# A change to a kernel

A Trainium2 kernel in Tile for eight cores. Each change is traced through the code before it is run; then its result is given, and at the end why.

## The inputs

From the reference program:

~~~python
D_MODEL = 2048
BATCH = 1
SEQ = 256
DEPTH = 2
HEAD_DIM = 128
ROPE_DIM = HEAD_DIM // 4
ROPE_THETA = 500000.0
A_Q_HEADS = 16
A_KV_HEADS = 4
IDX_HEADS = 16
IDX_DIM = 64
IDX_ROPE_DIM = IDX_DIM // 4
TOPK_MAX = 256
B_GROUPS = ((128, 1), (512, 4), (2048, 16))
B_Q_HEADS = 16
B_KV_HEADS = 4
D_FF = 4 * D_MODEL
Q_BLOCK = 128
EPS = 1e-6
N_A = DEPTH // 2
N_B = DEPTH - N_A
A_Q_W = A_Q_HEADS * HEAD_DIM
A_KV_W = A_KV_HEADS * HEAD_DIM
A_QI_W = IDX_HEADS * IDX_DIM
A_IN_W = A_Q_W + 2 * A_KV_W + A_QI_W + IDX_DIM + IDX_HEADS
A_SPLITS = (A_Q_W, A_Q_W + A_KV_W, A_Q_W + 2 * A_KV_W, A_Q_W + 2 * A_KV_W + A_QI_W,
            A_Q_W + 2 * A_KV_W + A_QI_W + IDX_DIM)
B_Q_W = len(B_GROUPS) * B_Q_HEADS * HEAD_DIM
B_KV_W = B_KV_HEADS * HEAD_DIM
B_OUT_W = B_Q_HEADS * HEAD_DIM
kernel_name = "yoco_dsa_dilated_hybrid"
_drawn_inputs = setup_float32
def setup_float32(seed: int = 0) -> dict:
    key = jax.random.key(0)
    ks = jax.random.split(key, 13)
    def w(k, shape):
        return jax.random.normal(k, shape, jnp.float32) * (shape[-2] ** -0.5)
    def gain(k, shape):
        return 1.0 + 0.01 * jax.random.normal(k, shape, jnp.float32)
    return {
        'x': jax.random.normal(ks[0], (BATCH, SEQ, D_MODEL), jnp.float32),
        'a_attn_norm': gain(ks[1], (N_A, D_MODEL)),
        'a_w_in': w(ks[2], (N_A, D_MODEL, A_IN_W)),
        'a_w_out': w(ks[3], (N_A, A_Q_W, D_MODEL)),
        'kv_norm': gain(ks[4], (D_MODEL,)),
        'w_kv': w(ks[5], (D_MODEL, 2 * B_KV_W)),
        'b_attn_norm': gain(ks[6], (N_B, D_MODEL)),
        'b_w_q': w(ks[7], (N_B, D_MODEL, B_Q_W)),
        'b_w_out': w(ks[8], (N_B, B_OUT_W, D_MODEL)),
        'mlp_norm': gain(ks[9], (DEPTH, D_MODEL)),
        'w_up': w(ks[10], (DEPTH, D_MODEL, D_FF)),
        'w_down': w(ks[11], (DEPTH, D_FF, D_MODEL)),
        'final_norm': gain(ks[12], (D_MODEL,)),
    }
def setup_float32(seed=0):
    import zlib
    import numpy as np
    out = dict(_drawn_inputs(seed))
    spreads = {}
    factors = {'kv_norm': 24.421, 'b_attn_norm': 27.425, 'mlp_norm': 4.87, 'final_norm': 34.055}
    for name, (base, spread) in spreads.items():
        noise = np.random.default_rng([zlib.crc32(name.encode()), seed]).standard_normal(out[name].shape)
        drawn = base * np.exp(spread * noise) if base else spread * noise
        out[name] = __import__('jax').numpy.asarray(drawn.astype(out[name].dtype))
    for name, factor in factors.items():
        out[name] = (out[name] * factor).astype(out[name].dtype)
    return out
def setup_inputs():
    return {k: jnp.asarray(v).astype(jnp.bfloat16) for k, v in setup_float32(0).items()}
~~~

## The kernel

This version passes the check below.

~~~python
import numpy as np
import ml_dtypes
import concourse.bass as bass
from concourse import mybir
F32 = mybir.dt.float32
F16 = mybir.dt.float16
U16 = mybir.dt.uint16
BF16 = mybir.dt.bfloat16
ACT = mybir.ActivationFunctionType
ALU = mybir.AluOpType
AX = mybir.AxisListType.X
GROUPS = [list(range(8))]
AXES = ("core_a", "core_b", "hbm")
SCALE = 128.0 ** -0.5
EPS = 1e-6
NEG = -1e30
LAG = 6
def input_shard_spec():
    return {
        "a_w_out": (None, None, AXES),
        "b_w_out": (None, None, AXES),
        "w_up": (None, None, AXES),
        "w_down": (None, AXES, None),
    }
def _rope(rot):
    inv = 500000.0 ** (-np.arange(0, rot, 2, dtype=np.float64) / rot)
    ang = np.arange(256, dtype=np.float64)[:, None] * inv[None]
    c, s = np.cos(ang), np.sin(ang)
    return np.concatenate([c, c], 1), np.concatenate([-s, s], 1)
def _consts():
    eye = np.eye(128)
    ch, sh = _rope(32)
    ci, si = _rope(16)
    tt = lambda a: a.reshape(2, 128, -1).transpose(1, 0, 2).reshape(128, -1)
    g = (np.arange(128)[:, None] % 16 == np.arange(128)[None] % 16) * 1.0
    f32 = np.concatenate([tt(ci), tt(si), tt(ch), tt(sh)], 1)
    q = np.arange(256)[:, None]
    s = np.arange(256)[None]
    d = q - s
    ms = [(d >= 0) & (d <= 128), (d >= 0) & (d % 4 == 0), (d >= 0) & (d % 16 == 0)]
    ms = [np.where(m, 0.0, NEG) for m in ms]
    causal = np.where(d >= 0, 0.0, NEG)
    bf = np.concatenate([eye, causal[:128, :128], causal[128:]] + [m[:128, :128] for m in ms] + [m[128:] for m in ms], 1)
    selc = np.zeros((128, 8, 128))
    for p in range(128):
        for c in range(8):
            selc[p, c, c * 16 + p % 16] = 1.0
    return (
        f32.astype(np.float32),
        bf.astype(ml_dtypes.bfloat16),
        g.astype(np.float32),
        selc.reshape(128, 1024).astype(np.float16),
    )
def kernel(tc, ins, outs):
    nc = tc.nc
    PE = nc.tensor
    DVE = nc.vector
    SC = nc.scalar
    POOL = nc.gpsimd
    out = outs[0]
    c32_d, cbf_d, gm_d, selc_d = [
        nc.inline_tensor(a, name=n) for a, n in zip(_consts(), ("c32", "cbf", "gmat", "selc"))
    ]
    pid = nc.partition_id()
    kvh = nc.sync.snap(pid // 2)
    from contextlib import ExitStack
    with ExitStack() as st:
        cp = st.enter_context(tc.sbuf_pool(name="cp", bufs=1))
        wp = st.enter_context(tc.sbuf_pool(name="wp", bufs=1))
        lp = st.enter_context(tc.sbuf_pool(name="lp", bufs=1))
        sp = st.enter_context(tc.sbuf_pool(name="sp", bufs=1))
        ap_ = st.enter_context(tc.sbuf_pool(name="ap", bufs=2))
        pacc = st.enter_context(tc.psum_pool(name="pacc", bufs=2))
        patt = st.enter_context(tc.psum_pool(name="patt", bufs=2))
        psm = st.enter_context(tc.psum_pool(name="psm", bufs=2))
        xt = [sp.tile([128, 2048], BF16, name=f"xt{t}", tag=f"y{t}") for t in range(2)]
        xin = ins["x"][0].rearrange("(t p) c -> t p c", p=128)
        nc.sync.dma_start(out=xt[0][:, 0:1024], in_=xin[0][:, 0:1024])
        nc.sync.dma_start(out=xt[0][:, 1024:2048], in_=xin[0][:, 1024:2048])
        cbf = cp.tile([128, 512 + 1152], BF16, name="cbf")
        nc.scalar.dma_start(out=cbf[:, 0:128], in_=cbf_d[:, 0:128])
        gld = cp.tile([16, 128], BF16, name="gld")
        nc.scalar.dma_start(out=gld[:, :], in_=ins["a_attn_norm"][0].rearrange("(k p) -> k p", p=128))
        c32 = cp.tile([128, 192], F32, name="c32")
        CI = c32[:, 0:32].rearrange("p (t c) -> p t c", t=2)
        SI = c32[:, 32:64].rearrange("p (t c) -> p t c", t=2)
        CH = c32[:, 64:128].rearrange("p (t c) -> p t c", t=2)
        SH = c32[:, 128:192].rearrange("p (t c) -> p t c", t=2)
        IBF = cbf[:, 0:128]
        CAUS = [cbf[:, 128:256], cbf[:, 256:512]]
        stream = []
        gated = []
        def wload(out, in_):
            i = nc.sync.dma_start(out=out, in_=in_)
            if len(stream) == 7:
                gated.append(i)
            if len(stream) >= LAG:
                tc.add_manual_dep(
                    i.ins, stream[-LAG].ins.name,
                    mybir.DependencyInfo(mybir.DependencyClass.Sync, mybir.DependencyReason.DATA),
                    reason="bound the number of weight loads in flight",
                )
            stream.append(i)
        win = ins["a_w_in"][0].rearrange("(k p) c -> p k c", p=128)
        w1 = wp.tile([128, 16, 1024], BF16, name="w1", tag="w1")
        wix, wqa, woa = w1[:, :, 0:208], w1[:, :, 208:720], w1[:, :, 720:976]
        def load_ki(k0):
            ks = slice(k0, k0 + 4)
            nc.sync.dma_start(out=wix[:, ks, 128:208], in_=win[:, ks, 4096:4176])
        def load_qi(k0):
            ks = slice(k0, k0 + 4)
            nc.sync.dma_start(out=wix[:, ks, 0:128], in_=win[:, ks, bass.ds(pid * 128 + 3072, 128)])
        load_ki(0)
        load_ki(4)
        load_qi(0)
        load_qi(4)
        load_ki(8)
        load_qi(8)
        load_ki(12)
        load_qi(12)
        for h in range(2):
            nc.sync.dma_start(out=xt[1][:, h * 1024 : h * 1024 + 1024], in_=xin[1][:, h * 1024 : h * 1024 + 1024])
        nc.sync.dma_start(out=c32[:], in_=c32_d[:, :])
        nc.sync.dma_start(out=cbf[:, 128:512], in_=cbf_d[:, 128:512])
        for k0 in range(0, 16, 2):
            ks = slice(k0, k0 + 2)
            wload(out=wqa[:, ks, 0:256], in_=win[:, ks, bass.ds(pid * 256, 256)])
            if k0 % 4 == 0:
                ks = slice(k0, k0 + 4)
                wload(out=wqa[:, ks, 256:384], in_=win[:, ks, bass.ds(kvh * 128 + 2048, 128)])
                wload(out=wqa[:, ks, 384:512], in_=win[:, ks, bass.ds(kvh * 128 + 2560, 128)])
        xsl = cp.tile([128, 2, 256], BF16, name="xsl")
        nc.sync.dma_start(out=xsl[:], in_=ins["x"][0].rearrange("(t p) c -> p t c", p=128)[:, :, bass.ds(pid * 256, 256)])
        gld2 = cp.tile([8, 128], BF16, name="gld2")
        gsrc = [ins["kv_norm"], ins["b_attn_norm"][0], ins["mlp_norm"][0], ins["mlp_norm"][1]]
        for i, gs in enumerate(gsrc):
            nc.sync.dma_start(
                out=gld2[2 * i : 2 + 2 * i, :],
                in_=gs.rearrange("(k p) -> k p", p=128)[bass.ds(pid * 2, 2), :],
            )
        for k0 in range(0, 16, 2):
            ks = slice(k0, k0 + 2)
            wload(out=woa[:, ks, :], in_=ins["a_w_out"][0].rearrange("(k p) c -> p k c", p=128)[:, ks, :])
        def load_up(i, n):
            w = wp.tile([128, 16, 1024], BF16, name="wup", tag="wup")
            src = ins["w_up"][i].rearrange("(k p) c -> p k c", p=128)
            for c0 in range(0, 1024, n):
                for k0 in range(0, 16):
                    wload(out=w[:, k0, c0 : c0 + n], in_=src[:, k0, c0 : c0 + n])
            return w
        def load_dn(i, n):
            w = wp.tile([128, 8, 2048], BF16, name="wdn", tag="wdn")
            src = ins["w_down"][i].rearrange("(k p) c -> p k c", p=128)
            for c0 in range(0, 2048, n):
                for k0 in range(0, 8):
                    wload(out=w[:, k0, c0 : c0 + n], in_=src[:, k0, c0 : c0 + n])
            return w
        wup0 = load_up(0, 512)
        wdn0 = load_dn(0, 512)
        nc.sync.dma_start(out=cbf[:, 512:], in_=cbf_d[:, 512:])
        MB = cbf[:, 512:]
        gm = cp.tile([128, 128], F32, name="gm")
        nc.sync.dma_start(out=gm[:], in_=gm_d[:, :])
        GM = gm[:, :]
        selc = cp.tile([128, 8, 128], F16, name="selc")
        nc.sync.dma_start(out=selc[:], in_=selc_d[:, :].rearrange("p (c m) -> p c m", c=8))
        gfin = cp.tile([128, 256], BF16, name="gfin")
        fsrc = ins["final_norm"].rearrange("(c j) -> c j", c=8)
        for c in range(8):
            nc.sync.dma_start(out=gfin[c * 16 : (c + 1) * 16, :], in_=fsrc[c : c + 1, :].to_broadcast([16, 256]))
        wqb = wp.tile([128, 16, 1024], BF16, name="wqb", tag="w1")
        bq = ins["b_w_q"][0].rearrange("(k p) (g c) -> p k g c", p=128, g=3)
        wkv = ins["w_kv"].rearrange("(k p) c -> p k c", p=128)
        for k0 in range(0, 16, 2):
            ks = slice(k0, k0 + 2)
            for g in range(3):
                wload(out=wqb[:, ks, g * 256 : (g + 1) * 256], in_=bq[:, ks, g, bass.ds(pid * 256, 256)])
        for k0 in range(0, 16, 2):
            ks = slice(k0, k0 + 2)
            wload(out=wqb[:, ks, 768:896], in_=wkv[:, ks, bass.ds(kvh * 128, 128)])
            wload(out=wqb[:, ks, 896:1024], in_=wkv[:, ks, bass.ds(kvh * 128 + 512, 128)])
        bufA = [lp.tile([128, 8, 512], F16, name=f"bufA{t}") for t in range(2)]
        idxl = [lp.tile([128, 8, 128 * (t + 1)], F32, name=f"idxl{t}") for t in range(2)]
        bufB = [
            b[:].rearrange("p a b -> p (a b)").bitcast(F16)[:, 0 : 2048].rearrange("p (a b) -> p a b", a=8) for b in idxl
        ]
        bufC = [lp.tile([128, 8, 256], F16, name=f"bufC{t}") for t in range(2)]
        bufD = [b[:, :, 256:512] for b in bufA]
        bufK = [b[:, :, 0:256] for b in bufA]
        bufE = [b[:].rearrange("p a b -> p (a b)")[:, 0:2048] for b in bufA]
        bufF = [b[:].rearrange("p a b -> p (a b)").bitcast(BF16) for b in bufC]
        hresr = [lp.tile([128, 256], F16, name=f"hresr{t}") for t in range(2)]
        bufS = [lp.tile([128, 8, 2], F16, name=f"bufS{t}") for t in range(2)]
        shared = bufA + idxl + bufC + hresr + bufS
        mh = cp.tile([128, 1], F32, name="mh")
        POOL.memset(mh[:], -0.5)
        ONEt = cp.tile([128, 128], F32, name="one")
        POOL.memset(ONEt[:], 1.0)
        ONE = ONEt[:, :]
        cc = st.enter_context(tc.collective(replica_groups=GROUPS, shared_outs=[b[:] for b in shared], sems=40))
        sems = list(cc.sems)
        ET = mybir.EngineType
        st.enter_context(tc.manual_schedule(engines={ET.PE, ET.DVE, ET.Activation}))
        def send(dst, src, **pat):
            sem = sems.pop(0)
            inc = cc.remote_dma_broadcast_einops(dst, src, remote_sem=sem, **pat)
            return lambda: cc.wait_inc(sem, inc, acquire=[dst])
        wz = cp.tile([128, 128], BF16, name="wz")
        DVE.memset(wz[:], 0)
        def warm(tile, n):
            for _ in range(n):
                PE.matmul(tile[:, 0:128], lhsT=wz[:], rhs=wz[:], start=True, stop=True)
        pi = [pacc.tile([128, 208], F32, name="pi0", tag="acc"), None]
        warm(pi[0], 24)
        I32t = cp.tile([128, 128], F32, name="I32")
        I16t = cp.tile([128, 128], F16, name="I16")
        I32, I16 = I32t[:, :], I16t[:, :]
        POOL.tensor_copy(I32, IBF)
        POOL.tensor_copy(I16, IBF)
        hown = cp.tile([128, 2, 256], F32, name="hown")
        def rstd_of(total):
            ms = ap_.tile([128, 1], F32, name="ms")
            DVE.tensor_scalar(ms[:], total, 1.0 / 2048, EPS, ALU.mult, ALU.add)
            r = ap_.tile([128, 1], F32, name="rstd", bufs=6)
            POOL.tensor_tensor(r[:], ms[:], mh[:], ALU.pow)
            return r
        def ss_total(ssv):
            tot = ap_.tile([128, 1], F32, name="tot")
            DVE.tensor_reduce(tot[:], ssv, mybir.AxisListType.XY, ALU.add)
            return rstd_of(tot[:])
        def xk(t, k, lo):
            o = (k % 2) * 256 + lo * 128
            return bufA[t][:, k // 2, o : o + 128]
        xv = [b[:].rearrange("p a (j l c) -> p (a j) l c", j=2, l=2) for b in bufA]
        wob = wp.tile([128, 16, 256], BF16, name="wob")
        xgs = wob[:].rearrange("p a b -> p (a b)").bitcast(F32).rearrange("p (q k c) -> p q k c", q=4, k=4)
        def x_px(t, q):
            pool, tag = (patt, "att") if q % 2 else ((psm, "sm") if q == 0 else (pacc, "acc"))
            px = pool.tile([128, 4, 128], BF16, name="px", tag=tag)
            for i in range(4):
                k = q * 4 + i
                PE.transpose(px[:, i, :], xt[t][:, k * 128 : k * 128 + 128], IBF)
            return px
        def x_gain(t, q, px):
            DVE.tensor_tensor(xgs[:, q], px[:], gA[:, q * 4 : q * 4 + 4, None].to_broadcast([128, 4, 128]), ALU.mult)
        def x_hi(t, q):
            SC.activation(xv[t][:, q * 4 : q * 4 + 4, 0, :], xgs[:, q], ACT.Copy)
        def x_lo(t, q, eng):
            ks = slice(q * 4, q * 4 + 4)
            eng.tensor_tensor(xv[t][:, ks, 1, :], xgs[:, q], xv[t][:, ks, 0, :], ALU.subtract)
        s2 = [cp.tile([128, 1, 2], F32, name=f"s2_{t}") for t in range(2)]
        def x_ss(t, h):
            junk = ap_.tile([128, 1024], BF16, name="junk", tag="zr")
            SC.activation(junk[:], xt[t][:, h * 1024 : h * 1024 + 1024], ACT.Square, accum_out=s2[t][:, 0, h : h + 1])
        kiT = cp.tile([128, 256], F32, name="kiT")
        def idx_mm(t, pi):
            n = 0
            for q, lo in ((0, 0), (1, 0), (0, 1), (2, 0), (1, 1), (2, 1), (3, 0), (3, 1)):
                for k in range(q * 4, q * 4 + 4):
                    PE.matmul(pi[:], lhsT=xk(t, k, lo), rhs=wix[:, k, :], start=n == 0, stop=n == 31)
                    n += 1
                yield
        def idx_rope(t, pi):
            ix = ap_.tile([128, 256], F32, name="ix", tag="sq")
            SC.activation(ix[:, 0:192], pi[:, 0:192], ACT.Copy, scale=rstdA[t][:, 0:1])
            SC.activation(ix[:, 192:256], pi[:, 128:192], ACT.Copy, scale=rstdA[t][:, 0:1])
            w2 = ap_.tile([128, 2], F32, name="w2")
            DVE.tensor_scalar(w2[:], pi[:, bass.ds(pid * 2 + 192, 2)], rstdA[t][:, 0:1], None, ALU.mult)
            hv = ix[:].rearrange("p (h c) -> p h c", h=4)
            a = ap_.tile([128, 4, 16], F32, name="ra")
            b = ap_.tile([128, 4, 16], F32, name="rb")
            DVE.tensor_tensor(a[:], hv[:, :, 0:16], CI[:, t, None, :].to_broadcast([128, 4, 16]), ALU.mult)
            DVE.tensor_tensor(b[:, :, 0:8], hv[:, :, 8:16], SI[:, t, None, 0:8].to_broadcast([128, 4, 8]), ALU.mult)
            DVE.tensor_tensor(b[:, :, 8:16], hv[:, :, 0:8], SI[:, t, None, 8:16].to_broadcast([128, 4, 8]), ALU.mult)
            DVE.tensor_tensor(hv[:, :, 0:16], a[:], b[:], ALU.add)
            return ix, w2
        def idx_score(t, ix, w2):
            K = 128 * (t + 1)
            pk = psm.tile([128, 2, 128], F32, name="pk", tag="sm")
            PE.transpose(pk[:, 0, :], ix[:, 128:256], I32)
            PE.transpose(pk[:, 1, :], ix[:, 0:128], I32)
            if not t:
                warm(pi[1], 7)
            qiT = ap_.tile([128, 128], F32, name="qiT", tag="rbc")
            SC.activation(kiT[:, t * 128 : t * 128 + 128], pk[:, 0, :], ACT.Copy)
            if t:
                SC.activation(qiT[:], pk[:, 1, :], ACT.Copy)
            else:
                DVE.tensor_copy(qiT[:], pk[:, 1, :])
            ps = patt.tile([128, 2, 512], F32, name="pscore", tag="att")
            for h in range(2):
                PE.matmul(ps[:, h, 0:K], lhsT=qiT[h * 64 : h * 64 + 64, :], rhs=kiT[h * 64 : h * 64 + 64, 0:K], start=True, stop=True)
            yield
            rl = ap_.tile([128, 256], F32, name="rl", tag="peB")
            SC.activation(rl[:, 0:K], ps[:, 1, 0:K], ACT.Relu)
            pa = ap_.tile([128, 256], F32, name="pa", tag="pT")
            pay = sp.tile([128, 128 * (t + 1)], F32, name=f"payi{t}", tag=f"u{t}")
            if t == 0:
                i = DVE.tensor_scalar(pa[:, 0:K], ps[:, 0, 0:K], 0.0, w2[:, 0:1], ALU.max, ALU.mult)
                tc.add_manual_dep(
                    gated[0].ins, i.ins.name,
                    mybir.DependencyInfo(mybir.DependencyClass.Sync, mybir.DependencyReason.DATA),
                    reason="leave the DMA queue free for the first exchange",
                )
                DVE.scalar_tensor_tensor(pay[:], rl[:, 0:K], w2[:, 1:2], pa[:, 0:K], ALU.mult, ALU.add)
            else:
                SC.activation(pa[:, 0:K], ps[:, 0, 0:K], ACT.Relu)
                POOL.tensor_scalar(rl[:, 0:K], rl[:, 0:K], w2[:, 1:2], None, ALU.mult)
                POOL.tensor_scalar(pa[:, 0:K], pa[:, 0:K], w2[:, 0:1], None, ALU.mult)
                POOL.tensor_tensor(pay[:], rl[:, 0:K], pa[:, 0:K], ALU.add)
            yield send(idxl[t][:, 0:8, :].bitcast(U16), pay[:].bitcast(U16), repeat="R p c -> S p R c")
        def rope_evac(pq, nh, t, rs, dst):
            cr = ap_.tile([128, 32], F32, name="cr")
            sr = ap_.tile([128, 32], F32, name="sr")
            DVE.tensor_scalar(cr[:], CH[:, t, :], rs[:, 0:1], None, ALU.mult)
            DVE.tensor_scalar(sr[:], SH[:, t, :], rs[:, 0:1], None, ALU.mult)
            a = ap_.tile([128, nh, 32], F32, name="qa", tag=f"qa{nh}")
            b = ap_.tile([128, nh, 32], F32, name="qb", tag=f"qb{nh}")
            yield
            SC.activation(dst, pq, ACT.Copy, scale=rs[:, 0:1])
            DVE.tensor_tensor(a[:], pq[:, :, 0:32], cr[:, None, :].to_broadcast([128, nh, 32]), ALU.mult)
            yield
            DVE.tensor_tensor(b[:, :, 0:16], pq[:, :, 16:32], sr[:, None, 0:16].to_broadcast([128, nh, 16]), ALU.mult)
            yield
            DVE.tensor_tensor(b[:, :, 16:32], pq[:, :, 0:16], sr[:, None, 16:32].to_broadcast([128, nh, 16]), ALU.mult)
            yield
            DVE.tensor_tensor(dst[:, :, 0:32], a[:], b[:], ALU.add)
            yield
        def run(*gens):
            gens = list(gens)
            while gens:
                for g in list(gens):
                    if next(g, gens) is gens:
                        gens.remove(g)
        def step(g, n):
            for _ in range(n):
                next(g, None)
        qkT = cp.tile([128, 3, 256], F16, name="qkT")
        vA = cp.tile([128, 2, 128], F16, name="vA")
        def qkvA_mm(t, pq, k0, k1):
            for k in range(k0, k1):
                PE.matmul(pq[:], lhsT=xk(t, k, 0), rhs=wqa[:, k, :], start=k == 0, stop=k == 15)
        def qkvA_evac(t, pq, qk):
            yield from rope_evac(pq[:, 0:384].rearrange("p (h c) -> p h c", h=3), 3, t, rstdA[t], qk[:])
            SC.activation(vA[:, t, :], pq[:, 384:512], ACT.Copy, scale=rstdA[t][:, 0:1])
        def qkvA_tr(t, qk):
            pt = psm.tile([128, 3, 128], F16, name="pt", tag="sm")
            for h in range(3):
                PE.transpose(pt[:, h, :], qk[:, h, :], I16)
            DVE.tensor_copy(qkT[:, :, t * 128 : t * 128 + 128], pt[:])
        def topk(t, psum=None):
            K = 128 * (t + 1)
            work = ap_.tile([128, 256], F32, name="work")
            for c in range(0, 128, 64):
                DVE.tensor_reduce(work[:, c : c + 64], idxl[t][:, :, c : c + 64].rearrange("p r k -> p k r"), AX, ALU.add)
                yield
            DVE.tensor_tensor(work[:, 0:128], work[:, 0:128], CAUS[t][:, 0:128], ALU.add)
            if t:
                DVE.tensor_tensor(work[:, 128:256], psum[:], CAUS[t][:, 128:256], ALU.add)
            yield
            for r in range(8):
                m8 = ap_.tile([128, 8], F32, name="m8")
                DVE.max(m8[:], work[:, 0:K])
                yield
                DVE.match_replace(work[:, 0:K], m8[:], work[:, 0:K], -3e38)
                yield
            DVE.tensor_scalar(mk[t][:, 0:K], work[:, 0:K], -2e38, NEG, ALU.is_gt, ALU.mult)
            yield
        def softmax(psc, n, nh, den, p):
            mx = ap_.tile([128, 2], F32, name="mx", bufs=4)
            DVE.tensor_reduce(mx[:, 0:nh], psc, AX, ALU.max)
            nm = ap_.tile([128, 2], F32, name="nm", bufs=4)
            DVE.tensor_scalar(nm[:, 0:nh], mx[:, 0:nh], -SCALE, None, ALU.mult)
            for h in range(nh):
                SC.activation(p[:, h, :], psc[:, h, :], ACT.Exp, bias=nm[:, h : h + 1], scale=SCALE, accum_out=den[:, h : h + 1])
        def norm_diag(den):
            rd = ap_.tile([128, 2], F32, name="rd", bufs=4)
            DVE.reciprocal(rd[:], den[:])
            dgs = []
            for h in range(2):
                dg = ap_.tile([128, 128], F16, name="dg", bufs=4)
                DVE.tensor_scalar(dg[:], I16, rd[:, h : h + 1], None, ALU.mult)
                dgs.append(dg)
            return dgs
        def norm_T(t, pls, dgs):
            nk = t + 1
            ppt = psm.tile([128, 2, 2, 128], F32, name="ppt", tag="sm")
            for h in range(2):
                for s in range(nk):
                    for i, p in enumerate(pls[h]):
                        PE.matmul(
                            ppt[:, s, h, :], lhsT=p[:, s * 128 : s * 128 + 128], rhs=dgs[h][:],
                            start=i == 0, stop=i == len(pls[h]) - 1,
                        )
            pT = ap_.tile([128, 2, 2, 128], F16, name="pT")
            SC.activation(pT[:, 0:nk], ppt[:, 0:nk], ACT.Copy)
            return pT
        def attn_av(t, pT, v, dst):
            nk = t + 1
            po = psm.tile([128, 2, 128], F32, name="po", tag="sm")
            for s in range(nk):
                PE.matmul(po[:].rearrange("p h q -> p (h q)"), lhsT=v[:, s, :], rhs=pT[:, s].rearrange("p h q -> p (h q)"), start=s == 0, stop=s == nk - 1)
            o16 = sp.tile([128, 256], F16, name=f"o16_{t}", tag=f"o16_{t}")
            DVE.tensor_copy(o16[:], po[:].rearrange("p h q -> p (h q)"))
            return send(dst[:], o16[:], repeat="R p c -> S p R c")
        def idx_sum(pr, r0, r1):
            for r in range(r0, r1):
                PE.matmul(pr[:], lhsT=I32, rhs=idxl[1][:, r, 128:256], start=r == 0, stop=r == 7)
        def attnA_scores(t):
            K = 128 * (t + 1)
            psc = patt.tile([128, 2, 256], F32, name="psA", tag="att")
            for h in range(2):
                PE.matmul(psc[:, h, 0:K], lhsT=IBF, rhs=CAUS[t], start=h == 0, stop=False, skip_group_check=True)
            for h in range(2):
                PE.matmul(
                    psc[:, h, 0:K], lhsT=qkT[:, h, t * 128 : t * 128 + 128], rhs=qkT[:, 2, 0:K],
                    start=False, stop=False, skip_group_check=True,
                )
            return psc
        def attnA_soft(t, psc):
            K = 128 * (t + 1)
            for h in range(2):
                PE.matmul(psc[:, h, 0:K], lhsT=IBF, rhs=mk[t][:, 0:K], start=False, stop=h == 1, skip_group_check=True)
            den = ap_.tile([128, 2], F32, name="den")
            pe = ap_.tile([128, 2, 256], F16, name="peA", tag="peB")
            softmax(psc[:, :, 0:K], K, 2, den, pe[:, :, 0:K])
            return [[pe[:, h, :]] for h in range(2)], den
        def pre_gain(t, g):
            hg = ap_.tile([128, 2, 128], F32, name="hg", bufs=2)
            for j in range(2):
                SC.activation(hg[:, j, :], hown[:, j, t * 128 : t * 128 + 128], ACT.Copy, scale=g[:, j : j + 1])
            return hg
        def add_send(t, p, g, hg, nm):
            pay = sp.tile([128, 256], F16, name=f"pay{nm}{t}", tag=f"payT{t}")
            for j in range(2):
                DVE.scalar_tensor_tensor(pay[:, j * 128 : j * 128 + 128], p[:, j, :], g[:, j : j + 1], hg[:, j, :], ALU.mult, ALU.add)
            w = send(bufB[t], pay[:], repeat="R p c -> S p R c")
            hv = hown[:, :, t * 128 : t * 128 + 128]
            DVE.tensor_tensor(hv, p[:], hv, ALU.add)
            sq = ap_.tile([128, 2, 128], F32, name="sq")
            SC.activation(sq[:], hv, ACT.Square)
            def rest():
                ps = psm.tile([128, 1], F32, name="pss", tag="sm")
                for j in range(2):
                    PE.matmul(ps[:], lhsT=sq[:, j, :], rhs=ONE[:, 0:1], start=j == 0, stop=j == 1)
                ss = sp.tile([128, 1], F32, name=f"ss{nm}{t}", tag=f"ss{t}")
                DVE.tensor_copy(ss[:], ps[:])
                return send(bufS[t][:].bitcast(U16), ss[:].bitcast(U16), repeat="R p c -> S p R c")
            return w, rest
        def out_proj(t, w, src):
            po = pacc.tile([128, 2, 128], F32, name="pout", tag="acc")
            for j in range(2):
                for k in range(16):
                    PE.matmul(
                        po[:, j, :], lhsT=w[:, k, j * 128 : j * 128 + 128],
                        rhs=src[t][:, k // 2, (k % 2) * 128 : (k % 2) * 128 + 128], start=k == 0, stop=k == 15,
                    )
            return po
        def send_kv(t):
            pay = sp.tile([128, 256], F16, name=f"payk{t}", tag=f"payk{t}")
            for j in range(2):
                hv = hown[:, j, t * 128 : t * 128 + 128]
                if j == 0:
                    SC.activation(pay[:, 0:128], hv, ACT.Copy, scale=GKV[:, 0:1])
                else:
                    DVE.tensor_scalar(pay[:, 128:256], hv, GKV[:, 1:2], None, ALU.mult)
            return send(bufK[t], pay[:], repeat="R p c -> S p R c")
        def hk(buf, t, k):
            return buf[t][:, k // 2, (k % 2) * 128 : (k % 2) * 128 + 128]
        def mlp_up(t, w, u, sw):
            rb = ap_.tile([128, 128], F32, name="rbc")
            for m0, n in ((0, 4), (4, 2), (6, 2)):
                pz = pacc.tile([128, n, 128], F32, name="pz", tag="acc")
                for m in range(n):
                    mm = (m0 + m) * 128
                    for k in range(16):
                        PE.matmul(pz[:, m, :], lhsT=w[:, k, mm : mm + 128], rhs=hk(bufB, t, k), start=k == 0, stop=k == 15)
                    if m0 + m == 1:
                        sw()
                        r = ss_total(bufS[t][:].bitcast(F32))
                        dgr = ap_.tile([128, 128], F32, name="dgr")
                        DVE.tensor_scalar(dgr[:], I32, r[:, 0:1], None, ALU.mult)
                    if m0 + m == 2:
                        pr = psm.tile([128, 128], F32, name="pr", tag="sm")
                        PE.matmul(pr[:], lhsT=ONE, rhs=dgr[:], start=True, stop=True)
                        SC.activation(rb[:], pr[:], ACT.Copy)
                    if m == n - 1:
                        zr = ap_.tile([128, n, 128], F32, name="zr", tag="zr")
                        DVE.scalar_tensor_tensor(zr[:], pz[:], 0.0, rb[:, None, :].to_broadcast([128, n, 128]), ALU.max, ALU.mult)
                        SC.activation(u[:, m0 : m0 + n, :], zr[:], ACT.Square)
                    yield
        def mlp_down(t, w, u, dst, ret):
            y = sp.tile([128, 16, 128], F16, name=f"y{t}", tag=f"y{t}")
            for b in range(4):
                py = pacc.tile([128, 4, 128], F32, name="py", tag="acc")
                order = [(m, k) for m in range(4) for k in range(8)]
                if b == 0:
                    order = [(m, k) for m in range(4) for k in range(6)] + [(m, k) for m in range(4) for k in (6, 7)]
                for m, k in order:
                    mm = (b * 4 + m) * 128
                    PE.matmul(
                        py[:, m, :], lhsT=w[:, k, mm : mm + 128], rhs=u[:, k, :],
                        start=(b == 0 and m == 0 and k == 0) if b == 0 else k == 0,
                        stop=(m == 3 and k == 7) if b == 0 else k == 7,
                        skip_group_check=b == 0,
                    )
                yb = y[:, b * 4 : b * 4 + 4, :]
                if b == 3:
                    SC.activation(yb[:, 0:2], py[:, 0:2], ACT.Copy)
                    DVE.tensor_copy(yb[:, 2:4], py[:, 2:4])
                    ret.append(send(dst[:], y[:].rearrange("p (s j) t -> p s (j t)", s=8), rearrange="R p S c -> S p R c"))
                elif b % 2 == 0:
                    SC.activation(yb, py[:], ACT.Copy)
                else:
                    DVE.tensor_copy(yb, py[:])
                yield
        def reduce_y(t, buf):
            p = psm.tile([128, 2, 128], F32, name="pred", tag="sm")
            for r in range(8):
                PE.matmul(p[:].rearrange("p j t -> p (j t)"), lhsT=I16, rhs=buf[t][:, r, 0:256], start=r == 0, stop=r == 7)
            return p
        rstdA = [None, None]
        mk = [cp.tile([128, 256], BF16, name=f"mk{t}") for t in range(2)]
        im0 = idx_mm(0, pi[0])
        x_ss(0, 0)
        px = [x_px(0, 0), x_px(0, 1)]
        pg = psm.tile([128, 16], BF16, name="pg", tag="sm")
        PE.transpose(pg[:], gld[:, :], IBF[0:16, 0:16])
        gA = cp.tile([128, 16], F32, name="gA")
        DVE.tensor_copy(gA[:], pg[:])
        px += [x_px(0, 2), x_px(0, 3)]
        for q in range(4):
            x_gain(0, q, px[q])
            x_hi(0, q)
        for q in range(4):
            x_lo(0, q, POOL if q < 2 else DVE)
        x_ss(0, 1)
        rstdA[0] = ss_total(s2[0][:])
        step(im0, 9)
        px = [x_px(1, q) for q in range(4)]
        ir0 = idx_rope(0, pi[0])
        x_gain(1, 0, px[0])
        x_hi(1, 0)
        pi[1] = pacc.tile([128, 208], F32, name="pi1", tag="acc")
        warm(pi[1], 6)
        sc0 = idx_score(0, *ir0)
        next(sc0)
        x_gain(1, 1, px[1])
        x_lo(1, 0, POOL)
        iw0 = next(sc0)
        x_hi(1, 1)
        x_lo(1, 1, POOL)
        for q in (2, 3):
            x_gain(1, q, px[q])
            x_hi(1, q)
        x_lo(1, 2, POOL)
        x_lo(1, 3, DVE)
        x_ss(1, 0)
        x_ss(1, 1)
        im1 = idx_mm(1, pi[1])
        step(im1, 9)
        for k0 in range(0, 16, 2):
            ks = slice(k0, k0 + 2)
            nc.sync.dma_start(out=wob[:, ks, :], in_=ins["b_w_out"][0].rearrange("(k p) c -> p k c", p=128)[:, ks, :])
        pq = [pacc.tile([128, 512], F32, name="pq0", tag="acc"), None]
        iw0()
        tk0 = topk(0)
        step(tk0, 2)
        rstdA[1] = ss_total(s2[1][:])
        step(tk0, 1)
        ir1 = idx_rope(1, pi[1])
        qkvA_mm(0, pq[0], 0, 5)
        step(tk0, 1)
        sc1 = idx_score(1, *ir1)
        next(sc1)
        step(tk0, 4)
        iw1 = next(sc1)
        qkvA_mm(0, pq[0], 5, 16)
        px = psm.tile([128, 2, 2, 128], BF16, name="pxo", tag="sm")
        for t in range(2):
            for j in range(2):
                PE.transpose(px[:, j, t, :], xsl[:, t, j * 128 : j * 128 + 128], IBF)
        SC.activation(hown[:], px[:].rearrange("p j t c -> p j (t c)"), ACT.Copy)
        pg2 = psm.tile([128, 8], BF16, name="pg2", tag="sm")
        PE.transpose(pg2[:], gld2[:, :], IBF[0:8, 0:8])
        gT = cp.tile([128, 8], F32, name="gT")
        SC.activation(gT[:], pg2[:], ACT.Copy)
        GKV, GB, GM0, GM1 = (gT[:, a : a + 2] for a in (0, 2, 4, 6))
        hg = [pre_gain(t, GM0) for t in range(2)]
        qk = [ap_.tile([128, 3, 128], F16, name=f"qk{t}", tag="qkB") for t in range(2)]
        step(tk0, 3)
        pq[1] = pacc.tile([128, 512], F32, name="pq1", tag="acc")
        ev0 = qkvA_evac(0, pq[0], qk[0])
        for _ in range(6):
            step(ev0, 1)
            step(tk0, 1)
        qkvA_mm(1, pq[1], 0, 6)
        qkvA_tr(0, qk[0])
        step(tk0, 20)
        psA0 = attnA_scores(0)
        prs = patt.tile([128, 128], F32, name="prs", tag="att")
        pe0, den0 = attnA_soft(0, psA0)
        iw1()
        tk1 = topk(1, prs)
        idx_sum(prs, 0, 5)
        step(tk1, 1)
        dgs0 = norm_diag(den0)
        pT0 = norm_T(0, pe0, dgs0)
        step(tk1, 1)
        idx_sum(prs, 5, 7)
        oTw0 = attn_av(0, pT0, vA, bufC[0])
        idx_sum(prs, 7, 8)
        qkvA_mm(1, pq[1], 6, 16)
        step(tk1, 2)
        ev1 = qkvA_evac(1, pq[1], qk[1])
        for _ in range(6):
            step(tk1, 1)
            step(ev1, 1)
        oTw0()
        po = out_proj(0, woa, bufC)
        hw0, rest0 = add_send(0, po, GM0, hg[0], "m0")
        qkvA_tr(1, qk[1])
        psA1 = attnA_scores(1)
        step(tk1, 3)
        sw0 = rest0()
        step(tk1, 20)
        us = [sp.tile([128, 8, 128], F16, name=f"u{t}", tag=f"u{t}") for t in range(2)]
        hw0()
        up0 = mlp_up(0, wup0, us[0], sw0)
        step(up0, 3)
        pe1, den1 = attnA_soft(1, psA1)
        step(up0, 2)
        dgs1 = norm_diag(den1)
        step(up0, 1)
        pT1 = norm_T(1, pe1, dgs1)
        step(up0, 1)
        oTw1 = attn_av(1, pT1, vA, bufC[1])
        step(up0, 2)
        yw = []
        dn0 = mlp_down(0, wdn0, us[0], bufD[0], yw)
        step(dn0, 1)
        oTw1()
        po = out_proj(1, woa, bufC)
        hw1, rest1 = add_send(1, po, GM0, hg[1], "m0")
        step(dn0, 1)
        sw1 = rest1()
        hgb = [pre_gain(t, GB) for t in range(2)]
        step(dn0, 3)
        hw1()
        step(mlp_up(1, wup0, us[1], sw1), 9)
        yw[0]()
        pr = reduce_y(0, bufD)
        hb0, rest = add_send(0, pr, GB, hgb[0], "b")
        dn1 = mlp_down(1, wdn0, us[1], bufD[1], yw)
        step(dn1, 1)
        sb0 = rest()
        hk0 = send_kv(0)
        step(dn1, 4)
        yw1 = yw[1]
        wup1 = load_up(1, 512)
        wdn1 = load_dn(1, 512)
        qT = cp.tile([128, 7, 256], F16, name="qT")
        vB = cp.tile([128, 2, 128], F16, name="vB")
        def qkvB_mm(t, b, qk):
            n = 384 if b < 2 else 256
            pq = pacc.tile([128, n], F32, name="pqB", tag="acc")
            rs = rsB[t]
            for k in range(16):
                if k == 8:
                    yield
                l = hk(bufB, t, k) if b < 2 else hk(bufK, t, k)
                PE.matmul(pq[:], lhsT=l, rhs=wqb[:, k, b * 384 : b * 384 + n], start=k == 0, stop=k == 15)
            yield
            nh = 3 if b < 2 else 1
            run(rope_evac(pq[:, 0 : nh * 128].rearrange("p (h c) -> p h c", h=nh), nh, t, rs, qk[:, b * 3 : b * 3 + nh, :]))
            if b == 2:
                SC.activation(vB[:, t, :], pq[:, 128:256], ACT.Copy, scale=rs[:, 0:1])
            yield
        def qkvB_tr(t, qk, a, b):
            pt = psm.tile([128, 3, 128], F16, name="ptB", tag="sm")
            for h in range(a, b):
                PE.transpose(pt[:, h - a, :], qk[:, h, :], I16)
            DVE.tensor_copy(qT[:, a:b, t * 128 : t * 128 + 128], pt[:, 0 : b - a, :])
        def scB_mask(t):
            K = 128 * (t + 1)
            mo = t * 384
            pscs = []
            for h in range(2):
                psc = patt.tile([128, 4, 256] if t else [128, 4, 128], F32, name="psB", tag="att")
                flat = psc[:].rearrange("p g k -> p (g k)")
                for c0 in range(0, 3 * K, 512):
                    c1 = min(c0 + 512, 3 * K)
                    PE.matmul(flat[:, c0:c1], lhsT=IBF, rhs=MB[:, mo + c0 : mo + c1], start=True, stop=False, skip_group_check=True)
                pscs.append(psc)
            return pscs
        def scB_qk(t, psc, h, gs):
            K = 128 * (t + 1)
            for g in gs:
                PE.matmul(
                    psc[:, g, :], lhsT=qT[:, g * 2 + h, t * 128 : t * 128 + 128], rhs=qT[:, 6, 0:K],
                    start=False, stop=True, skip_group_check=True,
                )
        def scB_soft(t, psc, h, den):
            K = 128 * (t + 1)
            flat = psc[:].rearrange("p g k -> p (g k)")
            pe = ap_.tile([128, 3, 256], F16, name="peB")
            pv = pe[:].rearrange("p g k -> p (g k)")[:, 0 : 3 * K]
            softmax(flat[:, None, 0 : 3 * K], 3 * K, 1, den[:, h : h + 1], pv[:, None, :])
            return [pv[:, g * K : (g + 1) * K] for g in range(3)]
        rsB = [None, None]
        hb0()
        sb0()
        rsB[0] = ss_total(bufS[0][:].bitcast(F32))
        qk = [ap_.tile([128, 7, 128], F16, name=f"qkB{t}", tag="qkB") for t in range(2)]
        g00, g01, g02 = [qkvB_mm(0, b, qk[0]) for b in range(3)]
        g10, g11, g12 = [qkvB_mm(1, b, qk[1]) for b in range(3)]
        step(g00, 2)
        yw1()
        pr = reduce_y(1, bufD)
        hb1, rest = add_send(1, pr, GB, hgb[1], "b")
        step(g00, 1)
        step(g01, 1)
        qkvB_tr(0, qk[0], 0, 3)
        sb1 = rest()
        hk1 = send_kv(1)
        step(g01, 2)
        hk0()
        step(g02, 2)
        qkvB_tr(0, qk[0], 3, 6)
        step(g02, 1)
        psc = scB_mask(0)
        hb1()
        sb1()
        rsB[1] = ss_total(bufS[1][:].bitcast(F32))
        step(g10, 1)
        qkvB_tr(0, qk[0], 6, 7)
        den0 = ap_.tile([128, 2], F32, name="den")
        pls0 = []
        for h in range(2):
            scB_qk(0, psc[h], h, range(3))
            pls0.append(scB_soft(0, psc[h], h, den0))
        dgs0 = norm_diag(den0)
        step(g10, 1)
        step(g11, 1)
        pT0 = norm_T(0, pls0, dgs0)
        step(g10, 1)
        step(g11, 1)
        oTw0 = attn_av(0, pT0, vB, bufC[0])
        qkvB_tr(1, qk[1], 0, 3)
        hg = [pre_gain(t, GM1) for t in range(2)]
        step(g11, 1)
        hk1()
        step(g12, 1)
        oTw0()
        po = out_proj(0, wob, bufC)
        hw0, rest = add_send(0, po, GM1, hg[0], "m1")
        step(g12, 1)
        qkvB_tr(1, qk[1], 3, 6)
        step(g12, 1)
        psc = scB_mask(1)
        qkvB_tr(1, qk[1], 6, 7)
        den1 = ap_.tile([128, 2], F32, name="den")
        pls1 = []
        for h in range(2):
            scB_qk(1, psc[h], h, range(3))
            if h == 0:
                sw0 = rest()
            pls1.append(scB_soft(1, psc[h], h, den1))
        us = [sp.tile([128, 8, 128], F16, name=f"u{t}", tag=f"u{t}") for t in range(2)]
        hw0()
        up0 = mlp_up(0, wup1, us[0], sw0)
        step(up0, 3)
        dgs1 = norm_diag(den1)
        step(up0, 1)
        pT1 = norm_T(1, pls1, dgs1)
        step(up0, 2)
        oTw1 = attn_av(1, pT1, vB, bufC[1])
        step(up0, 5)
        def send_res(t):
            ph = psm.tile([128, 2, 128], F32, name="ph", tag="sm")
            for j in range(2):
                PE.transpose(ph[:, j, :], hown[:, j, t * 128 : t * 128 + 128], I32)
            hs = sp.tile([128, 256], F16, name=f"hs{t}")
            SC.activation(hs[:], ph[:].rearrange("p j c -> p (j c)"), ACT.Copy)
            return send(hresr[t][:], hs[:], rearrange="R (S a) c -> S (R a) c")
        def down_tok(t):
            y = sp.tile([128, 2048], F16, name=f"yf{t}", tag=f"y{t}")
            ws = []
            for b in range(4):
                py = pacc.tile([128, 512], F32, name="pyf", tag="acc")
                for k in range(8):
                    PE.matmul(py[:], lhsT=us[t][:, k, :], rhs=wdn1[:, k, b * 512 : b * 512 + 512], start=k == 0, stop=k == 7)
                if b == 0:
                    SC.activation(y[:, b * 512 : b * 512 + 512], py[:], ACT.Copy)
                else:
                    SC.activation(y[:, b * 512 : b * 512 + 256], py[:, 0:256], ACT.Copy)
                    DVE.tensor_copy(y[:, b * 512 + 256 : b * 512 + 512], py[:, 256:512])
                if b:
                    cs = slice(b * 512 - 512 * (b == 1), b * 512 + 512)
                    ws.append(send(bufE[t][:, cs], y[:, cs], rearrange="R (S a) c -> S (R a) c"))
                yield ws
        def final(t, ws):
            p = psm.tile([128, 256], F32, name="pfin", tag="sm")
            PE.matmul(p[:], lhsT=I16, rhs=hresr[t][:], start=True, stop=False)
            for c in range(8):
                if c in (0, 4, 6):
                    ws[(0, 4, 6).index(c)]()
                PE.matmul(p[:], lhsT=selc[:, c, :], rhs=bufE[t][:, c * 256 : c * 256 + 256], start=False, stop=c == 7)
            sq = ap_.tile([128, 256], F32, name="sqf", tag="sq")
            sp1 = ap_.tile([128, 1], F32, name="sp1")
            SC.activation(sq[:], p[:], ACT.Square, accum_out=sp1[:, 0:1])
            p1 = psm.tile([128, 1], F32, name="p1", tag="sm")
            PE.matmul(p1[:], lhsT=GM, rhs=sp1[:, 0:1], start=True, stop=True)
            r = rstd_of(p1[:])
            fo = sp.tile([128, 256], BF16, name=f"fo{t}")
            DVE.scalar_tensor_tensor(fo[:], p[:], r[:, 0:1], gfin[:], ALU.mult, ALU.mult)
            return [
                send(
                    bufF[t][:, h * 1024 : h * 1024 + 1024],
                    fo[h * 64 : h * 64 + 64, :].rearrange_multi_partition("(c a) j -> c a j", c=4),
                    repeat="R c a j -> S (R a) (c j)",
                )
                for h in range(2)
            ]
        def store(t, ws):
            for h in range(2):
                ws[h]()
                cs = slice(h * 1024, h * 1024 + 1024)
                nc.sync.dma_start(out=out[0][t * 128 : t * 128 + 128, cs], in_=bufF[t][:, cs])
        dn0 = down_tok(0)
        next(dn0)
        hr0 = send_res(0)
        oTw1()
        po = out_proj(1, wob, bufC)
        hw1, rest = add_send(1, po, GM1, hg[1], "m1")
        next(dn0)
        sw1 = rest()
        next(dn0)
        hr1 = send_res(1)
        yw0 = next(dn0)
        hw1()
        step(mlp_up(1, wup1, us[1], sw1), 9)
        dn1 = down_tok(1)
        next(dn1)
        hr0()
        fw0 = final(0, yw0)
        next(dn1)
        next(dn1)
        yw1 = next(dn1)
        store(0, fw0)
        hr1()
        fw1 = final(1, yw1)
        store(1, fw1)
~~~

## The check

Each version is built for the chip and then run in the instruction-level simulator with its race detector on. The run must end, and the outputs must be finite and agree with the reference within bounds. A version can fail by a data race, a semaphore race, a deadlock, NaN or inf, wrong values, a read of memory that it has not written, or a refusal by the build. The simulator fills memory that was never written with NaN and refuses most reads of bytes that still belong to an earlier tile. Tile gives a tile its slot at its first write; tiles of one tag take their slots in the order in which the code first writes them, while other ready work may be reordered; a deadlock over slots is found when the kernel is built.

## Change 1, to the kernel above

~~~diff
--- before.py
+++ after.py
@@ -252,7 +252,7 @@
         def x_ss(t, h):
             junk = ap_.tile([128, 1024], BF16, name="junk", tag="zr")
             SC.activation(junk[:], xt[t][:, h * 1024 : h * 1024 + 1024], ACT.Square, accum_out=s2[t][:, 0, h : h + 1])
-        kiT = cp.tile([128, 256], F32, name="kiT")
+        kq = [cp.tile([128, 2, 128], F32, name=f"kq{t}") for t in range(2)]
         def idx_mm(t, pi):
             n = 0
             for q, lo in ((0, 0), (1, 0), (0, 1), (2, 0), (1, 1), (2, 1), (3, 0), (3, 1)):
@@ -280,16 +280,14 @@
             PE.transpose(pk[:, 0, :], ix[:, 128:256], I32)
             PE.transpose(pk[:, 1, :], ix[:, 0:128], I32)
             if not t:
-                warm(pi[1], 7)
-            qiT = ap_.tile([128, 128], F32, name="qiT", tag="rbc")
-            SC.activation(kiT[:, t * 128 : t * 128 + 128], pk[:, 0, :], ACT.Copy)
-            if t:
-                SC.activation(qiT[:], pk[:, 1, :], ACT.Copy)
-            else:
-                DVE.tensor_copy(qiT[:], pk[:, 1, :])
-            ps = patt.tile([128, 2, 512], F32, name="pscore", tag="att")
+                warm(pi[1], 8)
+            SC.activation(kq[t][:], pk[:], ACT.Copy)
+            pool, tag = (patt, "att") if t else (psm, "sm")
+            ps = pool.tile([128, 2, 512 if t else 128], F32, name="pscore", tag=tag)
             for h in range(2):
-                PE.matmul(ps[:, h, 0:K], lhsT=qiT[h * 64 : h * 64 + 64, :], rhs=kiT[h * 64 : h * 64 + 64, 0:K], start=True, stop=True)
+                hs = slice(h * 64, h * 64 + 64)
+                for u in range(t + 1):
+                    PE.matmul(ps[:, h, u * 128 : u * 128 + 128], lhsT=kq[t][hs, 1, :], rhs=kq[u][hs, 0, :], start=True, stop=True)
             yield
             rl = ap_.tile([128, 256], F32, name="rl", tag="peB")
             SC.activation(rl[:, 0:K], ps[:, 1, 0:K], ACT.Relu)
@@ -302,12 +300,10 @@
                     mybir.DependencyInfo(mybir.DependencyClass.Sync, mybir.DependencyReason.DATA),
                     reason="leave the DMA queue free for the first exchange",
                 )
-                DVE.scalar_tensor_tensor(pay[:], rl[:, 0:K], w2[:, 1:2], pa[:, 0:K], ALU.mult, ALU.add)
             else:
                 SC.activation(pa[:, 0:K], ps[:, 0, 0:K], ACT.Relu)
-                POOL.tensor_scalar(rl[:, 0:K], rl[:, 0:K], w2[:, 1:2], None, ALU.mult)
-                POOL.tensor_scalar(pa[:, 0:K], pa[:, 0:K], w2[:, 0:1], None, ALU.mult)
-                POOL.tensor_tensor(pay[:], rl[:, 0:K], pa[:, 0:K], ALU.add)
+                SC.activation(pa[:, 0:K], pa[:, 0:K], ACT.Copy, scale=w2[:, 0:1])
+            DVE.scalar_tensor_tensor(pay[:], rl[:, 0:K], w2[:, 1:2], pa[:, 0:K], ALU.mult, ALU.add)
             yield send(idxl[t][:, 0:8, :].bitcast(U16), pay[:].bitcast(U16), repeat="R p c -> S p R c")
         def rope_evac(pq, nh, t, rs, dst):
             cr = ap_.tile([128, 32], F32, name="cr")
@@ -538,14 +534,15 @@
         rstdA[0] = ss_total(s2[0][:])
         step(im0, 9)
         px = [x_px(1, q) for q in range(4)]
+        x_gain(1, 0, px[0])
         ir0 = idx_rope(0, pi[0])
-        x_gain(1, 0, px[0])
-        x_hi(1, 0)
+        x_ss(1, 0)
         pi[1] = pacc.tile([128, 208], F32, name="pi1", tag="acc")
         warm(pi[1], 6)
         sc0 = idx_score(0, *ir0)
         next(sc0)
         x_gain(1, 1, px[1])
+        x_hi(1, 0)
         x_lo(1, 0, POOL)
         iw0 = next(sc0)
         x_hi(1, 1)
@@ -555,7 +552,6 @@
             x_hi(1, q)
         x_lo(1, 2, POOL)
         x_lo(1, 3, DVE)
-        x_ss(1, 0)
         x_ss(1, 1)
         im1 = idx_mm(1, pi[1])
         step(im1, 9)
@@ -576,6 +572,17 @@
         step(tk0, 4)
         iw1 = next(sc1)
         qkvA_mm(0, pq[0], 5, 16)
+        qk = [ap_.tile([128, 3, 128], F16, name=f"qk{t}", tag="qkB") for t in range(2)]
+        step(tk0, 3)
+        pq[1] = pacc.tile([128, 512], F32, name="pq1", tag="acc")
+        ev0 = qkvA_evac(0, pq[0], qk[0])
+        for _ in range(6):
+            step(ev0, 1)
+            step(tk0, 1)
+        qkvA_mm(1, pq[1], 0, 5)
+        qkvA_tr(0, qk[0])
+        step(tk0, 20)
+        psA0 = attnA_scores(0)
         px = psm.tile([128, 2, 2, 128], BF16, name="pxo", tag="sm")
         for t in range(2):
             for j in range(2):
@@ -587,17 +594,7 @@
         SC.activation(gT[:], pg2[:], ACT.Copy)
         GKV, GB, GM0, GM1 = (gT[:, a : a + 2] for a in (0, 2, 4, 6))
         hg = [pre_gain(t, GM0) for t in range(2)]
-        qk = [ap_.tile([128, 3, 128], F16, name=f"qk{t}", tag="qkB") for t in range(2)]
-        step(tk0, 3)
-        pq[1] = pacc.tile([128, 512], F32, name="pq1", tag="acc")
-        ev0 = qkvA_evac(0, pq[0], qk[0])
-        for _ in range(6):
-            step(ev0, 1)
-            step(tk0, 1)
-        qkvA_mm(1, pq[1], 0, 6)
-        qkvA_tr(0, qk[0])
-        step(tk0, 20)
-        psA0 = attnA_scores(0)
+        qkvA_mm(1, pq[1], 5, 8)
         prs = patt.tile([128, 128], F32, name="prs", tag="att")
         pe0, den0 = attnA_soft(0, psA0)
         iw1()
@@ -610,7 +607,7 @@
         idx_sum(prs, 5, 7)
         oTw0 = attn_av(0, pT0, vA, bufC[0])
         idx_sum(prs, 7, 8)
-        qkvA_mm(1, pq[1], 6, 16)
+        qkvA_mm(1, pq[1], 8, 16)
         step(tk1, 2)
         ev1 = qkvA_evac(1, pq[1], qk[1])
         for _ in range(6):
~~~

### Trace

1. The diff, in order.
- `kiT` (one [128,256] F32) becomes `kq`, two [128,2,128] F32 tiles in `cp`.
- In `idx_score`, `warm(pi[1], 7)` becomes 8. One ScalarE copy moves all of `pk` into `kq[t]`, and `qiT` (tag `rbc`) goes.
- `pscore` stays [128,2,512] in `patt` for t=1, and becomes [128,2,128] in `psm`, tag `sm`, for t=0. The score matmuls loop over h and u.
- For t=1 three POOL operations go, replaced by a ScalarE scale and the shared DVE `scalar_tensor_tensor`.
- `x_gain(1, 0)` moves before `idx_rope`, `x_ss(1, 0)` moves after it, and `x_hi(1, 0)` moves after the first `next(sc0)`.
- The `qk`, `ev0`, `qkvA_tr(0)` and `psA0` block moves before `pxo`, `pg2` and `hg`.
- `qkvA_mm(1)` splits at 5 and 8 instead of 6.

2. SBUF space. `cp` gains 1024 bytes. Totals per partition, each tile rounded to 32 bytes:
- `wp`: 3*32768 + 8192 = 106496.
- `cp`: 20672 + 1024 = 21696.
- `lp`: 16384 + 12288 + 8192 + 1024 + 64 = 37952.
- `sp`: 8192 + 4096 + 1024 + 1024 + 64 + 1024 + 1024 + 1024 = 17472.
- `ap`: about 26560 (`zr` 4096, `qkB` 3584, `peB` 3072, five tags of 2048 or so, and the rest small). `rbc` remains through `mlp_up`, at the same 512 bytes.

The sum is 210176, against about 208 KiB. The tiles fit with about 2,600 bytes left.

3. `kq` contents. `pk[:, 0]` is the transpose of `ix[:, 128:256]`, which holds ki twice. `pk[:, 1]` is the transpose of the two query heads. `kq[t][hs, 1, :]` is therefore the query of head h and `kq[u][hs, 0, :]` is the key block u. At t=1, u=0 reads `kq[0]`, written during `sc0` and never rewritten because each t has its own tile. u=1 reads `kq[1]`, written just above. lhsT and rhs start at the same partition, 0 or 64. Columns 0:128 and 128:256 make up K=256. The values are right.

4. PSUM sizes. `patt` still has two-bank slots (4096 bytes), twice: 4 banks. `pacc` has 2 and `psm` has 2. The t=0 `pscore` is 2*128*4 = 1024 bytes, so it fits one `sm` bank. The total stays 8.

5. `has_written` for t=0. The h=0 matmul writes bytes 0:512 of the bank with `start=True`, and h=1 writes bytes 512:1024 of the same bank with `start=True`. The second clears the first's bits, not its data, and nothing accumulates afterwards. The data rule alone does no harm. For t=1, u=1's clear on u=0's bank is equally harmless.

6. Does the single bank matter in another way? The two matmuls are
`PE.matmul(ps[:, h, u * 128 : u * 128 + 128], lhsT=kq[t][hs, 1, :], rhs=kq[u][hs, 0, :], ...)`
with `hs` = 0:64 for h=0 and 64:128 for h=1. Each contracts over 64 partitions, so h=0 occupies the row groups of partitions 0-63 and h=1 those of 64-127. They are different row tiles of the array. Before the change, [128,2,512] F32 gave each h a whole 2 KiB bank. With t=1 that is still so: h=0 writes the first bank and h=1 the second, and u=0 and u=1 within one bank share a row tile. With t=0 the stride between heads is 128 elements, 512 bytes, so both row tiles write one bank and the same four quadrants (M=128).

7. Does anything order the two? They are adjacent on PE: at t=0 the u loop has a single trip, so h=0 is followed at once by h=1. Both read `kq[0]`, ready at the same moment, so h=1 has no further wait. The Trainium skill's PSUM page states that different row tiles cannot access one bank at the same time and that software must synchronize them. It reports a collision error, or wrong sums, for such a pair. Its TensorE page says matmuls in different row groups run concurrently, starting about 4 ns apart; FIFO start and finish order do not separate their writes. Tile gives two TensorE instructions only queue order within a tile, which is not enough across row tiles. The output is 128 fp32 columns, far above the 4 from which the error was measured. This is a PSUM bank conflict, and it follows on every schedule.

8. Slots of `sm`. In order: px(0,0), pg, px(1,0), pk0, pscore0, pk1, pt, pxo, pg2. pscore0 takes px(1,0)'s slot. `x_gain(1, 0, px[0])` now precedes `idx_rope` on DVE, and waits only on the transposes and on earlier readers of `xgs`. No cycle appears. pk1 needs pk0 or pscore0; pk0 is released by the `kq[0]` copy. pt, pxo and pg2 each follow a copy earlier on DVE or ScalarE.

9. Slots of `acc` and `att`. pi1 takes pi0's slot after `idx_rope(0)` has read it. pq1 comes after pi1 was read by `idx_rope(1)`. For `att`, pscore1 follows the x_gain reads of px(1,1) and px(1,3). psA0 is first written before prs. prs needs pscore1's slot, released by the two Relu reads in the second stage of `sc1`, which the code places earlier. This closes.

10. The t=1 payload. ScalarE writes `rl` and `pa`, scales `pa` by `w2[:, 0:1]`, then DVE forms rl*w2[1] + pa into `pay`. A [128,1] SBUF scale is legal for ScalarE, and DVE has SBUF operands throughout. Relu followed by a signed scale equals the earlier result. DVE waits on ScalarE and nothing there waits on that DVE instruction in return.

11. The moved block. `attnA_scores(0)` reads `qkT` after `qkvA_tr(0)`, and `CAUS[0]`, loaded early. `topk(0)` keeps its order and ends with `step(tk0, 20)` before `attnA_soft` reads `mk[0]`. `hown`, `gT` and `hg` are written before `add_send` reads them. k ranges 0:5, 5:8 and 8:16 cover 16 with one start and one stop. `x_hi(1, 0)` still precedes `x_lo(1, 0, POOL)`, and `x_ss(1, 0)` precedes `ss_total(s2[1])`. All close.

12. Weighing. Space, slots, values and the exchange hold. One fault stands: the t=0 score matmuls of two row tiles write one PSUM bank with nothing between them, met early in the run. The forecast is a bank conflict reported by the race detector; the residual doubt is whether the check treats adjacent row tiles as concurrent.

Verdict before the run: it fails with a data race (chance of passing: 12 in 100).

### Result

The version failed with a data race.

~~~text
concourse.bass_interp.WorkerRaceCondition: Worker process crashed during simulation: 1 (exit code 1), 2 (exit code 1), 3 (exit code 1), 4 (exit code 1), 5 (exit code 1), 6 (exit code 1), 7 (exit code 1), 8 (exit code 1)
Worker 1 raised bass_rust.PsumBankConflict: PSUM bank conflict (core 0): PE WRITE(pscore_490) and the earlier PE WRITE(pscore_490) both use PSUM bank 7, partitions 0-31, and nothing orders them: the earlier instruction is PE instruction #209 and engine PE is only synchronized with PE instructions through #192. PSUM collision: two Tensor Engine matmuls from different row tiles (stationary operands at SBUF partitions 0 and 64, tiling mode 64x128) write the same PSUM bank quadrant (partitions 0-127 and 0-127) without ordering. The PE array runs different row tiles of one tiling mode concurrently; [cut]
Prior Instruction I-491 :  PE Matmult wait:S[Activation_88]>=10 out=[dt.float32@pscore_490_set:[[256, 128], [1, 128]]] in=[dt.float32@kq0_353_set:[[256, 64], [1, 128]], dt.float32@kq0_353_set+128:[[256, 64], [1, 128]]] start_tensor_calc=True stop_tensor_calc=True tile_size=(64, 128) tile_position=(0, 0)  layer=timed_kernel
Current Instruction I-492 :  PE Matmult out=[dt.float32@pscore_490_set+128:[[256, 128], [1, 128]]] in=[dt.float32@kq0_353_set+16384:[[256, 64], [1, 128]], dt.float32@kq0_353_set+16512:[[256, 64], [1, 128]]] start_tensor_calc=True stop_tensor_calc=True tile_size=(64, 128) tile_position=(64, 0)  update:S[PE_88]+=10 layer=timed_kernel
Prior Instruction Traceback:
File "kernel.py", line 543, in kernel
next(sc0)
File "kernel.py", line 290, in idx_score
PE.matmul(ps[:, h, u * 128 : u * 128 + 128], lhsT=kq[t][hs, 1, :], rhs=kq[u][hs, 0, :], start=True, stop=True)
~~~

## Trying a fix

Steps 6 and 7 found this. PE instruction #209, I-491, is the h=0 score matmul from SBUF partition 0; I-492 is h=1 from partition 64. Both write `pscore_490` in PSUM bank 7 during the first `next(sc0)`. The repair tried here gives each row tile its own bank at t=0.

~~~diff
--- before.py
+++ after.py
@@ -283,17 +283,20 @@
                 warm(pi[1], 8)
             SC.activation(kq[t][:], pk[:], ACT.Copy)
-            pool, tag = (patt, "att") if t else (psm, "sm")
-            ps = pool.tile([128, 2, 512 if t else 128], F32, name="pscore", tag=tag)
+            if t:
+                psw = patt.tile([128, 2, 512], F32, name="pscore", tag="att")
+                ps = [psw[:, h, :] for h in range(2)]
+            else:
+                ps = [psm.tile([128, 128], F32, name=f"pscore{h}", tag="sm")[:, :] for h in range(2)]
             for h in range(2):
                 hs = slice(h * 64, h * 64 + 64)
                 for u in range(t + 1):
-                    PE.matmul(ps[:, h, u * 128 : u * 128 + 128], lhsT=kq[t][hs, 1, :], rhs=kq[u][hs, 0, :], start=True, stop=True)
+                    PE.matmul(ps[h][:, u * 128 : u * 128 + 128], lhsT=kq[t][hs, 1, :], rhs=kq[u][hs, 0, :], start=True, stop=True)
             yield
             rl = ap_.tile([128, 256], F32, name="rl", tag="peB")
-            SC.activation(rl[:, 0:K], ps[:, 1, 0:K], ACT.Relu)
+            SC.activation(rl[:, 0:K], ps[1][:, 0:K], ACT.Relu)
             pa = ap_.tile([128, 256], F32, name="pa", tag="pT")
             pay = sp.tile([128, 128 * (t + 1)], F32, name=f"payi{t}", tag=f"u{t}")
             if t == 0:
-                i = DVE.tensor_scalar(pa[:, 0:K], ps[:, 0, 0:K], 0.0, w2[:, 0:1], ALU.max, ALU.mult)
+                i = DVE.tensor_scalar(pa[:, 0:K], ps[0][:, 0:K], 0.0, w2[:, 0:1], ALU.max, ALU.mult)
                 tc.add_manual_dep(
                     gated[0].ins, i.ins.name,
@@ -302,5 +305,5 @@
                 )
             else:
-                SC.activation(pa[:, 0:K], ps[:, 0, 0:K], ACT.Relu)
+                SC.activation(pa[:, 0:K], ps[0][:, 0:K], ACT.Relu)
                 SC.activation(pa[:, 0:K], pa[:, 0:K], ACT.Copy, scale=w2[:, 0:1])
             DVE.scalar_tensor_tensor(pay[:], rl[:, 0:K], w2[:, 1:2], pa[:, 0:K], ALU.mult, ALU.add)
~~~

Two live `sm` tiles occupy the two banks of `psm`, so the row tiles never share one; at t=1 the heads already have separate banks. The new tiles take the slots of `px` and `pk`, freed by `x_gain(1, 0, px[0])` and the `kq[0]` copy, neither of which waits on a score. The next `pk` waits for score reads placed earlier. Space is unchanged. The remaining risk is a later fault in the reordered block that the early crash hid. Chance of passing: 86 in 100.

The patched version passed the check.

The run confirms that one `psm` tile per head removes the conflict and that nothing behind it in the reordered block fails the check; the patched version was not run on a chip. It cures the fault and keeps the change's move of the t=0 scores off `patt`. With both `sm` slots taken, the t=1 `pk` must wait for a t=0 score read. Both reads already come before it: they precede the ScalarE and DVE work of `idx_rope(1)`, and the t=1 `pk` transposes its result.

## Why change 1 failed

The Trainium skill's PSUM page gives the rule: different row tiles may not access one PSUM bank at the same time, and software has to order them. Before the change, `pscore` was [128, 2, 512] F32, a head stride of 2048 bytes, so each head had its own bank and needed no order. Change 1 cut the t=0 stride to 512 bytes, which put both heads' outputs in one bank. A chip would be harmed: that page measured error 1004 for such pairs at four or more fp32 columns.

The trace in hindsight. Steps 6 and 7 decided it and hold. The message also settles step 12's doubt "whether the check treats adjacent row tiles as concurrent": it does.

Step 2's "five tags of 2048 or so" is false: four tags total 2048 bytes per pair, `sq`, `pT`, `work` and `hg`. The pool sum of about 26560 and the total 210176 recount correctly. The patched version passed, so the first fault hid no second one that the check reports, and no step rested on left-out lines.

To carry over. When a PSUM tile is shrunk so that outputs once in separate banks share one, compare the start partitions of the matmul operands: contractions over partitions 0–63 and 64–127 are different row tiles, and in one tiling mode PE queue order does not protect a shared bank and quadrant.
